# A change to a kernel

A Trainium2 kernel in Tile. Each change is traced through the code before it is run; then its result is given, and at the end why.

## The inputs

From the reference program:

~~~python
D_MODEL = 1024
BATCH = 1
SEQ = 256
DEPTH = 2
CHUNK = 64
EPS = 1e-6
ROPE_BASE = 10000.0
RET_HEADS = 4
RET_DIM = 128
RET_VDIM = 128
ATT_HEADS = 8
ATT_DIM = 64
ATT_LEFT_CHUNKS = 8
REL_CLIP = 128
REL_SIZE = CHUNK - 1 + REL_CLIP + 1
SB_HEADS = 16
SB_DIM = 64
SB_BLOCK = 128
N_EXPERTS = 16
N_GROUPS = 4
TOP_K = 2
D_EXPERT = 512
N_EVEN = (DEPTH + 1) // 2
N_ODD = DEPTH // 2
RET_W = RET_HEADS * RET_DIM
RET_VW = RET_HEADS * RET_VDIM
ATT_W = ATT_HEADS * ATT_DIM
EVEN_IN = 2 * RET_W + 2 * RET_VW + 3 * ATT_W
EVEN_MIX = RET_VW + ATT_W
EVEN_SPLITS = (RET_W, 2 * RET_W, 2 * RET_W + RET_VW, 2 * RET_W + 2 * RET_VW,
               2 * RET_W + 2 * RET_VW + ATT_W, 2 * RET_W + 2 * RET_VW + 2 * ATT_W)
SB_W = SB_HEADS * SB_DIM
ODD_IN = 3 * SB_W
HEAD_DIM = 64
ROPE_DIM = HEAD_DIM // 4
ROPE_THETA = 500000.0
Q_BLOCK = 128
FOX_HEADS = D_MODEL // (2 * HEAD_DIM)
NSA_HEADS = D_MODEL // (2 * HEAD_DIM)
NSA_KV_GROUPS = 2
NSA_HPG = NSA_HEADS // NSA_KV_GROUPS
def setup_inputs(seed=0):
    out = dict(first_inputs(seed))
    for name, value in second_inputs(seed + 1).items():
        if name != "x":
            out[name + "_2"] = value
    return out
def setup_inputs(seed=0):
    import zlib
    import numpy as np
    out = dict(_drawn_inputs(seed))
    spreads = {}
    factors = {'att_q_norm_g': 8.0,
     'att_k_norm_g': 3.837,
     'ev_cmp_pos_k_2': 29.431,
     'ev_cmp_pos_v_2': 4.089,
     'od_lambda_2': 8.0,
     'od_subln_g_2': 64.0,
     'att_rel_bias': 3.241}
    for name, (base, spread) in spreads.items():
        noise = np.random.default_rng([zlib.crc32(name.encode()), seed]).standard_normal(out[name].shape)
        drawn = base * np.exp(spread * noise) if base else spread * noise
        out[name] = __import__('jax').numpy.asarray(drawn.astype(out[name].dtype))
    for name, factor in factors.items():
        out[name] = (out[name] * factor).astype(out[name].dtype)
    return out
~~~

## The kernel

This version passes the check below. Parts that the changes do not touch are left out, as marked.

~~~python
import math
from collections import deque
from contextlib import ExitStack, contextmanager
import numpy as np
import concourse.bass as bass
import concourse.tile as tile
from concourse import mybir
from concourse._compat import with_exitstack
F32 = mybir.dt.float32
F32R = mybir.dt.float32r
BF16 = mybir.dt.bfloat16
I32 = mybir.dt.int32
# ... lines 13 to 17 left out
P = 128
# ... lines 19 to 52 left out
def shape_constants():
# ... lines 54 to 59 left out
    keep, ko = _pack([
# ... lines 61 to 67 left out
        ("before", np.tile(np.concatenate([np.arange(4)[None, :] > np.arange(4)[:, None],
                                           np.arange(4)[None, :] < np.arange(4)[:, None]], axis=1).reshape(1, 32), (P, 1))),
# ... lines 70 to 72 left out
        ("slots", np.tile(np.arange(1, 257), (P, 1))),
# ... lines 74 to 101 left out
    return {"keep": keep, "masks": masks, "first": first, "hot": np.ascontiguousarray(hot)}, ko, fo
class Net:
    def __init__(self, ctx, tc, I, C, ko, fo):
        self.tc, self.nc, self.I, self.C = tc, tc.nc, I, C
# ... lines 106 to 111 left out
        self.sp = en(tc.tile_pool(name="sp", bufs=2))
# ... lines 113 to 118 left out
        self.stream, self.split_units, self.raws, self.live, self.hold = deque(), deque(), {}, 0, False
# ... lines 120 to 135 left out
    def bank(self, shape, name="bk", dt=F32):
# ... lines 137 to 141 left out
        elif len(shape) == 4:
# ... lines 143 to 185 left out
    def plan_out(self, W, order=None):
# ... lines 187 to 208 left out
        I = self.I
# ... lines 210 to 395 left out
    def norm_cols(self, ps, hT, t, k0, A=None, B=None, act=None):
# ... lines 397 to 402 left out
        f = self.sp.tile([P, 4, P], F32, tag="e1", name="hTf")
# ... lines 404 to 447 left out
    def start(self):
        nc, I = self.nc, self.I
        self.kt = self.gp.tile([P, self.C["keep"].shape[1]], F32, name="kt")
# ... lines 451 to 462 left out
        cc = self.sp.tile([8, P], F32, tag="gt", name="cc")
        o, r, n = self.ko["inv2"]
        self.dma(cc, I["c"].rearrange("o (k p) -> (o k) p", p=P))
        self.dma(self.kt[:, 0:o + n], self.C["keep"][:, 0:o + n])
# ... lines 467 to 469 left out
    def biases(self):
        I = self.I
        v = self.sp.tile([P, P], F32, tag="e2", name="v1")
# ... lines 473 to 480 left out
    def vectors(self):
        nc, I = self.nc, self.I
        o = sum(self.ko["inv2"][::2])
        v2 = self.sp.tile([P, P], F32, tag="e2", name="v2")
        mk = self.sp.tile([P, 3 * P], F32, tag="e2", name="mk")
        small = lambda out, in_: self.tc.keep_in_program_order(nc.gpsimd.dma_start(out, in_))
        nc.vector.memset(v2, 0.0)
        self.dma(self.kt[:, o:], self.C["keep"][:, o:])
# ... lines 489 to 516 left out
    def ada(self, n):
        nc, I = self.nc, self.I
        for l, w, half in [self.ada_todo.popleft() for _ in range(n)]:
# ... lines 520 to 531 left out
            row = self.sp.tile([P, 512], F32, tag="gt", name="adarow")
# ... lines 533 to 555 left out
    def out_start(self, oT, W, ks, parts, order=None):
# ... lines 557 to 593 left out
    def add_gated(self, gate):
        V = self.nc.vector
        def done(t, ps):
            for c in range(2):
                tmp = self.sp.tile([P, 512], F32, tag="e2", name="gt2")
# ... lines 599 to 602 left out
    def post_norm(self, ps, t, gbc):
# ... lines 604 to 609 left out
        for c in range(2):
            tmp.append(self.sp.tile([P, 512], F32, tag="e2", name="gt2"))
# ... lines 612 to 626 left out
    def att_rows(self, ap, qT, kT, more=None, mask=None, scale=1.0, tag=""):
# ... lines 628 to 632 left out
        if more is not None:
            more(ps)
# ... lines 635 to 646 left out
    def p_T(self, ap, p, bufs=2):
# ... lines 648 to 659 left out
    def weights_rows(self, ap, qT, kT, more=None, mask=None, gate=None):
        V = self.nc.vector
        p, sm = self.att_rows(ap, qT, kT, more, mask)
# ... lines 663 to 676 left out
    def rel_setup(self):
        nc, I = self.nc, self.I
        hot = self.sp.tile([96, 2, 384], F32, tag="xn", name="hot", bufs=1)
        self.dma(hot, self.C["hot"].rearrange("(a p) u -> p a u", p=96))
        rb = self.sp.tile([8, 192], F32, tag="e2", name="rb")
# ... lines 682 to 686 left out
        rbT = self.sp.tile([96, 2, 8], F32, tag="gt", name="rbT")
# ... lines 688 to 691 left out
        ext = self.sp.tile([8, 384], F32, tag="gt", name="rbE")
# ... lines 693 to 695 left out
    def mixer0(self):
        nc, I = self.nc, self.I
        W = I["even_w_in"][0]
        fo = self.fo
        with self.phase("m0") as ap:
# ... lines 701 to 736 left out
            def rotated(dst):
                def evac(t, ps):
                    v = ps.rearrange("p (h two d) -> p h two d", h=4, two=2)
                    t1 = self.sp.tile([P, 4, 2, 64], F32, tag="e1", name="e1")
                    t2 = self.sp.tile([P, 4, 2, 64], F32, tag="e2", name="e2")
# ... lines 742 to 755 left out
            def normed(i, g, scale):
                def evac(t, ps):
                    sq = self.sp.tile([P, 512], F32, tag="e1", name="e1")
# ... lines 759 to 764 left out
                    qn = self.sp.tile([P, 8, 64], F32, tag="e2", name="e2")
# ... lines 766 to 801 left out
            for t in range(2):
                sq = self.sp.tile([P, 512], F32, tag="e1", name="e1")
# ... lines 804 to 807 left out
                g = self.sp.tile([P, 4, 128], F32, tag="e2", name="e2")
# ... lines 809 to 824 left out
            def scores(h):
# ... lines 826 to 828 left out
                def more(ps):
                    for i in range(2):
                        mm(ps[:, 0:128], anti, hk[:, i, 128:256], start=False, stop=False)
                        mm(ps[:, 128:384], anti, hk[:, i, :], start=False, stop=False)
                at[h] = self.weights_rows(ap, att["qk"][b:b + 64, 0, h // 2, :], att["qk"][b:b + 64, 1, h // 2, :], more, "chunk")
# ... lines 834 to 848 left out
    def moe(self, l):
        nc, I, tc = self.nc, self.I, self.tc
# ... lines 851 to 853 left out
        with self.phase(f"moe{l}", MOE_RING, True) as mp:
# ... lines 855 to 859 left out
            rwa = self.sp.tile([P, KD, NE], F32, tag="gt", name="rwa")
            rwh = mp.tile([P, KD, NE], F32R, name="rwh")
            rwl = mp.tile([P, KD, NE], F32R, name="rwl")
# ... lines 863 to 867 left out
            rb = mp.tile([NE, 1], F32, name="rb")
# ... lines 869 to 871 left out
            sc = mp.tile([P, 2, 16], F32, name="sc")
            xh = mp.tile([P, 2, D], F32R, name="xh")
            xl = mp.tile([P, 2, D], F32R, name="xl")
# ... lines 875 to 886 left out
            def scored(t):
                lg = self.sp.tile([NE, P], F32, tag="gt", name="lg")
                nc.scalar.activation(lg, pl[t], AF.Identity, bias=rb)
                self.tr(pt[:, t, :], lg)
                nc.scalar.activation(sc[:, t, :], pt[:, t, :], AF.Sigmoid)
            self.run(self.norm_tile(self.x, 0, xn, 0, hT, 0))
            logits(0)
            self.norm_rows(self.x, 1, xn, 1)
            for k0 in (0, 4):
                self.norm_cols(self.norm_turn(xn, 1, k0), hT, 1, k0)
            logits(1)
            scored(0)
            parts(0)
            parts(1)
            scored(1)
            sel = mp.tile([P, 2, 16], F32, name="sel")
            V.tensor_tensor(sel, sc, rbias.unsqueeze(1).to_broadcast([P, 2, 16]), op=ALU.add)
            def rank(val, n, nm):
                c = self.sp.tile([P, n, 4, 8], F32, tag="gt", name=nm + "c")
                own = val.unsqueeze(3).to_broadcast([P, n, 4, 4])
                other = val.unsqueeze(2).to_broadcast([P, n, 4, 4])
                V.tensor_tensor(c[:, :, :, 0:4], other, own, op=ALU.is_gt)
                V.tensor_tensor(c[:, :, :, 4:8], other, own, op=ALU.is_ge)
                m = self.k("before").rearrange("p (a b) -> p a b", a=4).unsqueeze(1).to_broadcast([P, n, 4, 8])
                V.tensor_tensor(c, c, m, op=ALU.mult)
                r = mp.tile([P, n, 4], F32, name=nm + "r")
                V.tensor_reduce(r, c, axis=AX.X, op=ALU.add)
                return r
            sel4 = sel.rearrange("p t (g e) -> p (t g) e", e=4)
            pair = mp.tile([P, 8, 6], F32, name="pair")
            V.tensor_tensor(pair[:, :, 0:3], sel4[:, :, 0:3], sel4[:, :, 1:4], op=ALU.add)
            V.tensor_tensor(pair[:, :, 3:5], sel4[:, :, 0:2], sel4[:, :, 2:4], op=ALU.add)
            V.tensor_tensor(pair[:, :, 5:6], sel4[:, :, 0:1], sel4[:, :, 3:4], op=ALU.add)
            gs = mp.tile([P, 2, 4], F32, name="gs")
            V.tensor_reduce(gs.rearrange("p t g -> p (t g)"), pair, axis=AX.X, op=ALU.max)
            re = rank(sel4, 8, "e")
            rg = rank(gs, 2, "g")
            V.tensor_scalar(re, re, 1.5, None, op0=ALU.is_lt)
            pick = mp.tile([P, 2, 16], BF16, name="pick")
            V.scalar_tensor_tensor(pick.rearrange("p t (g e) -> p (t g) e", e=4),
                                   rg.rearrange("p t g -> p (t g)").unsqueeze(2).to_broadcast([P, 8, 4]), 0.5, re,
                                   op0=ALU.is_lt, op1=ALU.mult)
            pr = self.bank([P, 2, 16], name="pr")
            ones = self.b16["ones"]
            mm(pr[:, 0, :], self.b16["lexc"], pick[:, 0, :], start=True, stop=True)
            mm(pr[:, 1, :], ones, pick[:, 0, :], start=True, stop=False)
            mm(pr[:, 1, :], self.b16["lexc"], pick[:, 1, :], start=False, stop=True)
            rk = mp.tile([P, 2, 16], F32, name="rk")
            V.scalar_tensor_tensor(rk, pr, 1.0, pick, op0=ALU.add, op1=ALU.mult)
            pc = self.bank([1, 16], name="pc")
            mm(pc, ones[:, 0:1], pick[:, 0, :], start=True, stop=False)
            mm(pc, ones[:, 0:1], pick[:, 1, :], start=False, stop=True)
            cnt = mp.tile([1, 8], F32, name="cnt")
            V.tensor_reduce(cnt, pc.rearrange("p (a b) -> p a b", b=2), axis=AX.X, op=ALU.max)
            V.tensor_tensor(cnt[:, 7:8], cnt[:, 0:1], cnt[:, 7:8], op=ALU.max)
            cnti = mp.tile([1, 8], I32, name="cnti")
            V.tensor_copy(cnti, cnt)
            cs = mp.tile([P, 2, 16], F32, name="cs")
            V.tensor_tensor(cs, sc, pick, op=ALU.mult)
            den = mp.tile([P, 2], F32, name="den")
            V.tensor_reduce(den, cs, axis=AX.X, op=ALU.add)
            V.reciprocal(den, den)
            V.tensor_tensor(cs, cs, den.unsqueeze(2).to_broadcast([P, 2, 16]), op=ALU.mult)
            ch = mp.tile([P, 2, 16], F32R, name="ch")
            cl = mp.tile([P, 2, 16], F32R, name="cl")
            self.split(cs, ch, cl)
            def hot(ps, c0, n):
                m = 2 * len(ps)
                oh = mp.tile([P, 2, m, n], F32R, tag=f"oh{m}", name="oh")
                io = slots[:, c0:c0 + n].unsqueeze(1).to_broadcast([P, m, n])
                for t in range(2):
                    e = rk[:, t, 2 * ps[0]:2 * ps[0] + m].unsqueeze(2).to_broadcast([P, m, n])
                    V.tensor_tensor(oh[:, t, :, :], e, io, op=ALU.is_equal)
                return oh.rearrange("p t e s -> p t (e s)")
            def gather(oh, hg):
                n = oh.shape[2]
                per = min(512 // n, 4)
                for b0 in range(0, KD, per):
                    ph = self.bank([P, per, n], name="ph")
                    for b in range(per):
                        for i, (t, xx) in enumerate(((0, xh), (0, xl), (1, xh), (1, xl))):
                            mm(ph[:, b, :], xx[:, t, 128 * (b0 + b):128 * (b0 + b) + 128], oh[:, t, :],
                               start=i == 0, stop=i == 3)
                    for b in range(per):
                        k = b0 + b
                        nc.scalar.activation(hg[:, k, :], ph[:, b, :], AF.Identity,
                                             scale=A[:, k:k + 1], bias=B[:, k:k + 1])
            def places(oh, p, r):
                pS = self.bank([P, 256], name="pS")
                pw = self.bank([P, 16], name="pw")
                for t in range(2):
                    self.tr(pS[:, 128 * t:128 * t + 128], oh[t].bitcast(F32))
                    mm(pw, oh[t], ch[:, t, :], start=t == 0, stop=False)
                    mm(pw, oh[t], cl[:, t, :], start=False, stop=t == 1)
                Sm = mp.tile([P, 256], F32R, tag="Sma" if r else "Sm", name="Sm", bufs=1 if r else 2)
                ws = mp.tile([P, 1], F32, tag="wsa" if r else "ws", name="ws", bufs=1 if r else 2)
                nc.scalar.copy(Sm, pS)
                m = 32 if r else 64
                for i in range(P // m):
                    e = 2 * p + i % 2
                    nc.scalar.copy(ws[m * i:m * i + m, :], pw[m * i:m * i + m, e:e + 1])
                return Sm, ws
            def up(p, W):
                if p % 2 == 0:
                    oh = hot((p, p + 1), 0, 64)
                    hg = self.sp.tile([P, KD, 256], F32, tag="xn", name="hg", bufs=1)
                    gather(oh, hg)
                    self.first = oh, hg
                oh, hg = self.first
                q = slice(128 * (p % 2), 128 * (p % 2) + 128)
                pg = self.bank([P, 512], name="pg")
                pu = self.bank([P, 512], name="pu")
                for w, pp in ((W[0], pg), (W[1], pu)):
                    for k in range(KD):
                        for j in range(2):
                            mm(pp[64 * j:64 * j + 64, :], hg[:, k, q][:, 64 * j:64 * j + 64], w[j][k // 4][:, k % 4, :],
                               start=k == 0, stop=k == KD - 1, tile_position=(0, 64 * j))
                Sm, ws = places([oh[:, t, q] for t in range(2)], p, 0)
                hd = self.sp.tile([P, 512], F32, tag="e1", name="hd")
                nc.scalar.activation(hd, pg, AF.Silu)
                V.tensor_tensor(hd, hd, pu, op=ALU.mult)
                pt = self.bank([P, 4, P], name="hT")
                for k in range(4):
                    self.tr(pt[:, k, :], hd[:, 128 * k:128 * k + 128])
                hidT = self.sp.tile([P, 4, P], F32, tag="e2", name="hidT")
                V.tensor_copy(hidT, pt)
                return hidT, Sm, ws
            def scatter(py, t, c, Sm, eh, el):
                mm(py, Sm, eh, start=True, stop=False)
                mm(py, Sm, el, start=False, stop=True)
                xs = self.x[:, t, 512 * c:512 * c + 512]
                V.tensor_tensor(xs, xs, py, op=ALU.add)
            def down(W, hidT, Sm, ws, last=False):
                eo = self.htp.tile([P, 4, 512], F32R, tag="hThi", name="eo")
                for c in range(2):
                    cs = slice(512 * c, 512 * c + 512)
                    po = self.bank([P, 512], name="po")
                    for k in range(4):
                        for j in range(2):
                            mm(po[64 * j:64 * j + 64, :], hidT[:, k, 64 * j:64 * j + 64],
                               W[2][j][k // 2][:, k % 2, cs], start=k == 0, stop=k == 3, tile_position=(0, 64 * j))
                    of = self.sp.tile([P, 512], F32, tag="gt", name="of")
                    V.scalar_tensor_tensor(of, po, ws, gate[:, cs], op0=ALU.mult, op1=ALU.mult)
                    self.split(of, eo[:, c, :], eo[:, 2 + c, :])
                    if last and c == 0:
                        self.table("natural_log_exp_and_others")
                if last:
                    self.split_ahead(PRE)
                for c in range(2):
# ... lines 1036 to 1042 stand in the diff
                pp = self.bank([P, 512], name="pgu")
                for gu in ((0, 1),) if W else ((0,), (1,)):
                    w = W[:2] if W else [weights(src, 512, p) if c in gu else None
                                         for c, src in enumerate(("exp_w_gate", "exp_w_up"))]
                    for k in range(KD):
                        for c in gu:
                            for j in range(2):
                                i = 2 * c + j
                                mm(pp[32 * i:32 * i + 32, :], hg[:, k, 32 * j:32 * j + 32], w[c][j][k // 4][:, k % 4, :],
                                   start=k == 0, stop=k == KD - 1, tile_position=(0, 32 * i))
                twice = self.sp.tile([P, 2, 2, 64], F32R, tag="gt", name="ohd")
                V.tensor_copy(twice, oh.unsqueeze(2).to_broadcast([P, 2, 2, 64]))
                Sm, ws = places([twice[:, t].rearrange("p c s -> p (c s)") for t in range(2)], p, r)
                hd = self.sp.tile([P, 512], F32, tag="gt", name="hda")
                nc.scalar.copy(hd, pp)
# ... lines 1058 to 1066 stand in the diff
                    for i in range(4):
                        j, c = i % 2, i // 2
                        mm(po[32 * i:32 * i + 32, :], hidT[:, k, 32 * j:32 * j + 32],
                           w[j][k // 2][:, k % 2, 512 * c:512 * c + 512], start=k == 0, stop=k == 3,
                           tile_position=(0, 32 * i))
                of = self.sp.tile([P, 512], F32, tag="gt", name="of")
                for c in range(2):
                    h = slice(64 * c, 64 * c + 64)
                    V.scalar_tensor_tensor(of[h, :], po[h, :], ws[h, :], gate[h, 512 * c:512 * c + 512], op0=ALU.mult,
                                           op1=ALU.mult)
                eo = self.htp.tile([P, 4, 512], F32R, tag="hThi", name="eo")
                self.split(of, eo[:, 0, :], eo[:, 1, :])
                for c in range(2):
# ... lines 1080 to 1109 stand in the diff
        V, Sc = nc.vector, nc.scalar
        mm = nc.tensor.matmul
        with self.phase("m1") as ap:
            oT = ap.tile([P, KD, S], F32R, name="oTh"), ap.tile([P, KD, S], F32R, name="oTl")
            hT = self.norm_T(self.x, *self.scale_shift(1, 0))
            part = {}
            nuinc = ap.tile([P, P], F32R, name="nuinc")
            nones = ap.tile([P, P], F32R, name="nones")
            V.tensor_copy(nuinc, self.k("nuinc"))
            V.tensor_copy(nones, self.k("nones"))
            def dense(g):
                qT = ap.tile([P, 2, S], F32, tag="qT", name="qT", bufs=2)
                kT = ap.tile([P, 2, S], F32, tag="kT", name="kT", bufs=2)
                v = ap.tile([P, 2, 256], F32, tag="v", name="v", bufs=2)
                part[g] = qT, kT, v
                yield from self.lin_rows(hT, W[:, 2048 + 256 * g:2304 + 256 * g], lambda t, ps: self.copy(v[:, t, :], ps))
                yield from self.lin_cols(hT, W[:, 256 * g:256 * g + 256],
                                         lambda b, ps: Sc.activation(qT[:, b, :], ps, AF.Copy, scale=0.125))
                yield from self.lin_cols(hT, W[:, 1024 + 256 * g:1280 + 256 * g], lambda b, ps: self.copy(kT[:, b, :], ps))
            st = {}
            def scores(i):
                if i % 4 == 0:
                    self.drain()
                    if i < 12:
                        self.todo.append(dense(i // 4 + 1))
                    else:
                        self.todo.append(self.out_start(oT, I["odd_w_out"][0], 6, [(0, 0), (0, 1), (1, 0)]))
                b, m = 64 * (i % 2), i % 4 // 2
                qT, kT, _ = part[i // 4]
                q, k = qT[b:b + 64, m, :], kT[b:b + 64, m, :]
                z = self.bank([P, 384], name="z")
                mm(z[:, 0:256], k[:, 0:128], q, start=True, stop=False)
                mm(z[:, 256:384], k[:, 128:256], q[:, 128:256], start=False, stop=False)
                self.add_mask(z, "stick")
                u = ap.tile([P, 384], F32, tag="u", name="u", bufs=4)
                V.tensor_scalar(u, z, 60.0, None, op0=ALU.min)
                Sc.activation(u, u, AF.Exp)
                Sc.activation(u, u, AF.Ln, bias=1.0)
                V.tensor_tensor(u, u, z, op=ALU.max)
                uh = ap.tile([P, 384], F32R, tag="uh", name="uh", bufs=3)
                ul = ap.tile([P, 384], F32R, tag="ul", name="ul", bufs=3)
                self.split(u, uh, ul)
                st[i] = z, uh, ul
            def sums(i):
                z, *us = st[i]
                for u in us:
                    mm(z[:, 0:256], nuinc, u[:, 0:256], start=False, stop=False, skip_group_check=True)
                    mm(z[:, 128:256], nones, u[:, 256:384], start=False, stop=False, skip_group_check=True)
                    mm(z[:, 256:384], nuinc, u[:, 256:384], start=False, stop=u is us[1], skip_group_check=True)
                a = ap.tile([P, 384], F32, tag="a", name="a", bufs=3)
                Sc.activation(a, z, AF.Exp)
                st[i] = a
            def out(i):
                b, a = 64 * (i % 2), st[i]
                if i % 2 == 0:
                    st["o"] = self.bank([P, 256], name="so")
                o, v = st["o"], part[i // 4][2]
                vs = slice(64 * (i % 4), 64 * (i % 4) + 64)
                mm(o[b:b + 64, :], v[:, 0, vs], a[:, 0:256], start=True, stop=False, tile_position=(0, b))
                mm(o[b:b + 64, 128:256], v[:, 1, vs], a[:, 256:384], start=False, stop=True, tile_position=(0, b))
                if i % 2:
                    Sc.copy(oT[0][:, i // 2, :], o)
                    V.tensor_tensor(oT[1][:, i // 2, :], o, oT[0][:, i // 2, :].bitcast(F32), op=ALU.subtract)
                    self.ready = i // 2 + 1
            self.along(self.ada(8), ADA1)
            self.run(dense(0))
            self.flush()
            self.pipe(16, (scores, sums, out), 1)
            self.drain()
            self.settle()
            self.out_end(self.add_gated(self.gate[1, 2]))
    def rope_setup(self):
        nc = self.nc
        V = nc.vector
        with self.tc.tile_pool(name="rp", bufs=1) as rp:
            pi = rp.tile([P, 2], I32, name="pi")
            nc.scalar.dma_start(pi, self.I["positions_2"].rearrange("o (t p) -> p (o t)", p=P))
            pf = rp.tile([P, 2], F32, name="pf")
            V.tensor_copy(pf, pi)
            ang = rp.tile([P, 2, 8], F32, name="ang")
# ... lines 1190 to 1214 left out
    def rope_rows(self, view, t, nh):
# ... lines 1216 to 1218 left out
        a = self.sp.tile([P, 4, nh, 8], F32, tag="e2", name="rope")
# ... lines 1220 to 1225 left out
    def mixer2(self):
        nc, I = self.nc, self.I
        V, Sc, G = nc.vector, nc.scalar, nc.gpsimd
        mm = nc.tensor.matmul
        W = I["ev_w_in_2"][0]
        with self.phase("m2") as ap:
# ... lines 1232 to 1250 left out
            def rows(c0, n, more=None):
                def evac(t, ps):
                    self.copy(R[:, t, c0 - 1536:c0 - 1536 + n], ps)
                    if more is not None:
                        more(t)
# ... lines 1256 to 1271 left out
            def prepared(t):
# ... lines 1273 to 1276 left out
                qs = self.sp.tile([P, 4, 2, 64], F32, tag="gt", name="qs")
# ... lines 1278 to 1310 left out
            def compressed():
# ... lines 1312 to 1315 left out
                pp = self.bank([P, 2, 16], name="posT")
                for i in range(2):
                    self.tr(pp[:, i, :], pos[:, i, :])
                V.tensor_copy(posT, pp)
                for i, (nm, c0) in enumerate((("k", 520), ("v", 648))):
# ... lines 1321 to 1326 left out
                    Y[nm] = self.sp.tile([P, 16, 2, 16], F32, tag="e1", name="Y")
# ... lines 1328 to 1339 left out
                for nm in "kv":
# ... lines 1341 to 1346 left out
                    part.append(self.sp.tile([P, P], F32, tag="e2", name="cpart"))
# ... lines 1348 to 1370 left out
                rep = self.sp.tile([P, 2, 4, 16], F32, tag="e2", name="rep")
# ... lines 1372 to 1430 left out
            def scores(h):
# ... lines 1432 to 1437 left out
                def more(ps):
                    sel = selr[:, h:h + 1].to_broadcast([72, P])
                    mm(ps[:, 0:128], sel, fall[:, 0:128], start=False, stop=False)
                    mm(ps[:, 128:384], sel, fall[:, 0:256], start=False, stop=False)
                at[h] = self.weights_rows(ap, fx["qk"][b:b + 64, 0, h // 2, :], fx["qk"][b:b + 64, 1, h // 2, :], more)
# ... lines 1443 to 1465 left out
    def mixer3(self):
        nc, I = self.nc, self.I
        V, Sc, G = nc.vector, nc.scalar, nc.gpsimd
        mm = nc.tensor.matmul
        W = I["od_w_in_2"][0]
        lam_init = 0.8 - 0.6 * math.exp(-0.3 * 1)
        with self.phase("m3") as ap:
# ... lines 1473 to 1487 left out
            def dense(g):
# ... lines 1489 to 1492 left out
                def rotated(dst, sc):
                    def evac(t, ps):
                        rows = self.sp.tile([P, 256], F32, tag="e1", name="e1")
# ... lines 1496 to 1570 left out
    def cross(self, l):
        nc, I = self.nc, self.I
        V, Sc = nc.vector, nc.scalar
        mm = nc.tensor.matmul
        with self.phase(f"ca{l}") as ap:
# ... lines 1576 to 1614 left out
            for t in range(2):
                oo = self.sp.tile([P, 512], F32, tag="e1", name="e1")
# ... lines 1617 to 1622 left out
    def ffn(self, l):
        nc, I = self.nc, self.I
        V, Sc = nc.vector, nc.scalar
        mm = nc.tensor.matmul
        with self.phase(f"ff{l}", 2) as ap:
# ... lines 1628 to 1632 left out
            def up(f):
                pp = self.bank([P, 2, 256], name="pgu")
                for i, W in enumerate((wg, wu)):
                    wh, wl = self.unit(W)
                    for k in range(KD):
                        self.mm3(pp[:, i, :], (wh[:, k, :], wl[:, k, :]), (hi[:, k, :], lo[:, k, :]), k == 0, k == KD - 1)
                    self.free()
                g = ap.tile([P, 256], F32, tag="g", name="g", bufs=2)
                Sc.activation(g, pp[:, 0, :], AF.Silu)
                V.tensor_tensor(g, g, pp[:, 1, :], op=ALU.mult)
# ... lines 1643 to 1646 left out
            def down(f, t):
                if t == 0:
                    act[f] += self.unit(wd)
                gh, gl, wh, wl = act[f]
                ts = slice(128 * t, 128 * t + 128)
                for c in range(2):
                    cs = slice(512 * c, 512 * c + 512)
                    self.mm3(y[t][c], (gh[:, ts], gl[:, ts]), (wh[:, 0, cs], wl[:, 0, cs]), f == 0, f == nf - 1)
                if t:
                    self.free()
            late = nf - 3
            for f in range(nf + 1):
                if f < nf:
                    up(f)
                if f:
                    down(f - 1, 0)
                    if f - 1 < late:
                        down(f - 1, 1)
            self.post_norm(y[0], 0, gbc)
            self.hold = True
            for f in range(late, nf):
                down(f, 1)
            self.post_norm(y[1], 1, gbc)
@with_exitstack
def tile_net(ctx, tc, I, C, ko, fo, out, stages=None):
    nc = tc.nc
    net = Net(ctx, tc, I, C, ko, fo)
    on = lambda s: stages is None or s in stages
# ... lines 1675 to 1691 left out
    elif on("moe1"):
# ... lines 1693 to 1719 left out
    arrays, I = {}, {}
# ... lines 1721 to 1723 left out
        I[name] = nc.dram_tensor(f"in_{name}", a.shape, mybir.dt.from_np(a.dtype), kind="ExternalInput").ap()
# ... lines 1725 to 1734 left out
~~~

## The check

Each version is built for the chip and then run in the instruction-level simulator with its race detector on. The run must end, and the outputs must be finite and agree with the reference within bounds. A version can fail by a data race, a semaphore race, a deadlock, NaN or inf, wrong values, a read of memory that it has not written, or a refusal by the build. The simulator fills memory that was never written with NaN and refuses most reads of bytes that still belong to an earlier tile. Tile gives a tile its slot at its first write; tiles of one tag take their slots in the order in which the code first writes them, while other ready work may be reordered; a deadlock over slots is found when the kernel is built. The race detector takes semaphore waits and drains, with what follows from them, as order. Queue order serves between TensorE's matmuls and transposes, except in the row-tile case below; on another engine it does not order a compute instruction's write after an earlier compute instruction's read, whatever the distance. It also counts as data races, when nothing orders them, two engines on one PSUM bank and 32-partition quadrant, reads included; two matmuls from different row tiles of one tiling mode into one bank and quadrant; and two Pool instructions in which different Q7 cores both read or both write the same 16 partitions, the cores being counted from each operand's start partition. A wait on an engine's compute instruction covers its earlier compute instructions. Most reads of SBUF or PSUM bytes last written under another tensor's name are refused, padding included.

## Change 1, to the kernel above

~~~diff
--- before.py
+++ after.py
@@ -1036,7 +1036,7 @@
                     for t in range(2):
                         scatter(self.bank([P, 512], name="py"), t, c, Sm[:, 128 * t:128 * t + 128],
                                 eo[:, c, :], eo[:, 2 + c, :])
-            def more(p, r, W):
+            def more_up(p, r, W, hidT):
                 oh = hot((p,), 32 + 32 * r, 32)
                 hg = self.sp.tile([P, KD, 64], F32, tag="e1", name="hga")
                 gather(oh, hg)
@@ -1058,9 +1058,10 @@
                 pt = self.bank([P, 4, P], name="hT")
                 for k in range(4):
                     self.tr(pt[:, k, :], hd[:, 128 * k:128 * k + 128])
-                hidT = self.sp.tile([P, 4, 64], F32, tag="gt", name="hidTa")
                 nc.scalar.activation(hidT, pt[:, :, 0:64], AF.Silu)
                 V.tensor_tensor(hidT, hidT, pt[:, :, 64:128], op=ALU.mult)
+                return Sm, ws
+            def more_down(p, W, hidT, Sm, ws):
                 po = self.bank([P, 512], name="po")
                 w = W[2] if W else weights("exp_w_down", 256, p)
                 for k in range(4):
@@ -1080,30 +1081,39 @@
                     h = slice(64 * c, 64 * c + 64)
                     for t in range(2):
                         scatter(self.bank([P, 512], name="py"), t, c, Sm[h, 128 * t:128 * t + 128], eo[h, 0, :], eo[h, 1, :])
+            def rounds(p, r, W):
+                if r < 7:
+                    with tc.If(count > 32 + 32 * r):
+                        for pp, w in ((p, W), (0, None))[:1 + (p == 7)]:
+                            hidT = self.sp.tile([P, 4, 64], F32, tag="gt", name="hidTa")
+                            Sm, ws = more_up(pp, r, w, hidT)
+                            more_down(pp, w, hidT, Sm, ws)
+                        rounds(p, r + 1, W)
             engines = (mybir.EngineType.PE, mybir.EngineType.DVE, mybir.EngineType.Activation)
             def weights(src, step, p):
                 return [[self.load(w[k0:k0 + step, :]) for k0 in range(0, w.shape[0], step)]
                         for w in (I[src][l, 2 * p], I[src][l, 2 * p + 1])]
-            def again(p, r):
-                if r < 7:
-                    with tc.If(count > 32 + 32 * r):
-                        more(p, r, W)
-                        if p == 7:
-                            more(0, r, None)
-                        again(p, r + 1)
             for p in range(8):
                 W = [weights("exp_w_gate", 512, p), weights("exp_w_up", 512, p), weights("exp_w_down", 256, p)]
                 if p:
                     count = nc.values_load(cnti[0:1, p:p + 1], min_val=0, max_val=S,
                                            engines=engines + (mybir.EngineType.SP,) * (p == 7))
                 own = up(p, W)
-                if p == 7:
+                if p == 0:
+                    down(W, *own)
+                elif p < 7:
+                    hidT = self.sp.tile([P, 4, 64], F32, tag="e2", name="hidTb")
+                    with tc.If(count > 64):
+                        Sm, ws = more_up(p, 1, W, hidT)
+                        rounds(p, 2, W)
+                    down(W, *own)
+                    with tc.If(count > 64):
+                        more_down(p, W, hidT, Sm, ws)
+                else:
                     self.turn, self.nload = [self.ring] * RING, 0
-                if p:
-                    again(p, 1)
-                if p == 7:
+                    rounds(p, 1, W)
                     self.resume()
-                down(W, *own, p == 7)
+                    down(W, *own, True)
     def mixer1(self):
         nc, I = self.nc, self.I
         W = I["odd_w_in"][0]
~~~

### Trace

1. Hunks in diff order.
 - Hunk 1 renames `more(p, r, W)` to `more_up(p, r, W, hidT)`. It keeps `hot`, `gather`, the PSUM tile `pgu`, `ohd`, `places` and `hda`. Among its tags are `oh2`, e1, gt, `Sma` and `wsa`.
 - Hunk 2 drops the inner gt tile `hidTa`. The passed `hidT` is written instead, `Sm, ws` are returned, and `more_down(p, W, hidT, Sm, ws)` starts at `po`.
 - Hunk 3 adds `rounds(p, r, W)`, which allocates `hidTa` in tag gt, calls both halves and recurses. It removes `again`. The p loop now has three cases. For p = 1..6 it allocates `hidTb` (tag e2), runs `more_up` for round 1 and then `rounds(p, 2, W)` in one If, calls `down`, and runs `more_down` in a second If. For p = 7 it runs `rounds(7, 1, W)`, `resume` and `down(..., True)`.

2. Names and arguments.
 - `more_up(pp, r, w, hidT)` matches its signature, and so does `more_up(p, 1, W, hidT)`.
 - `weights` is defined before the loop runs, so `weights("exp_w_down", 256, p)` in `more_down` resolves at call time.
 - `count` is assigned for p >= 1, and every use is at p >= 1.
 - `((p, W), (0, None))[:1 + (p == 7)]` has one entry for p < 7 and two for p = 7. The call for expert pair 0 with W None thus still happens only at p = 7, as in the removed lines.

3. Thresholds.
 - The removed `again(p, 1)` tested `count > 64`. The new If for p = 1..6 also tests 64, and `rounds(p, 2, W)` tests 96.
 - The last round is r = 6, at 224, and the recursion stops at r = 7. For p = 7, `rounds(7, 1, W)` starts at 64.
 - `hot((p,), 32 + 32 * r, 32)` covers slots 64 to 95 for r = 1, which is unchanged.
 - The two Ifs in one p iteration test the same register value, so the second is taken exactly when the first was. `hidT`, `Sm` and `ws` are therefore written whenever `more_down` reads them.

4. Tag gt, with 2 bufs in pool `sp`.
 - In `rounds`, `hidTa` is created before `ohd` and `hda`, but its first write is the Silu activation after the transposes of `hda`. The first writes are then `ohd`, `hda`, `hidTa`, `of`.
 - `ohd` was last read by the `places` matmuls, so `hidTa` can take its slot. `of` takes the slot of `hda`, whose last read is the transposes.
 - That is the order the code had before. In round 1 for p = 1..6, `hidTb` is not in gt, which only lowers the pressure.

5. Tag e2, with 2 bufs.
 - `up(p, W)` writes `hidT` (e2), which `down(W, *own)` reads later. `hidTb` is written in the first If and read in the second.
 - The question is whether a third e2 tile is written while both are alive. `rounds(p, 2, W)` uses gt for `hidTa`, and `hot`, `gather`, `places`, `more_down` and `down` name no e2 tile in the printed lines. `down` for p < 7 has `last=False`, so neither `table` nor `split_ahead` is called.
 - Two tiles fit two slots. The next `up` writes a new e2 tile once `down` has finished with the older one, and that does not depend on later code.
 - `hidTb` has shape [P, 4, 64], smaller than the tag's largest tile [P, 4, P], so there is no growth.

6. Tag e1 and hThi.
 - `hga` (e1) is last read by the matmuls into `pp` within the same `more_up`.
 - `eo` is written in each `more_down` and `down` and read by its own scatters. It never spans the new gap.

7. PSUM.
 - `pp`, `pt`, `pS` and `pw` are all consumed within `more_up`. `po` is allocated in `more_down`.
 - No bank is carried across the `down` call. The `bank` body is left out, but these lifetimes do not stretch.

8. `Sm` and `ws`. These now leave `more_up` and are read in `more_down`. Their allocation is `Sm = mp.tile([P, 256], F32R, tag="Sma" if r else "Sm", name="Sm", bufs=1 if r else 2)` and `ws = mp.tile([P, 1], F32, tag="wsa" if r else "ws", name="ws", bufs=1 if r else 2)`. With r nonzero, each tag has exactly one slot. Run for p = 1:
 - `up(1, W)` calls `places(..., p, 0)`, which uses tags `Sm` and `ws` with two bufs. They are separate from the tags in question.
 - First If, `more_up(1, 1, W, hidT)`: `places(..., p, r)` with r = 1 gives tile S1 in `Sma` and w1 in `wsa`. S1 is written by `nc.scalar.copy(Sm, pS)` and takes the only slot.
 - Next, in the same If, `rounds(1, 2, W)` opens `tc.If(count > 96)` and calls `more_up(1, 2, W, hidTa)`. `places` with r = 2 gives S2 and w2 in the same tags. The copy into S2 is its first write and needs the only `Sma` slot.
 - S1 is still to be read by `scatter(..., Sm[h, 128 * t:128 * t + 128], ...)` in `more_down(p, W, hidT, Sm, ws)`, and w1 by `ws[h, :]` there. That call is in the second If, after `down`.

9. Can the wait be satisfied by another route?
 - The slot of S1 is released only when all its accessors are done, and the matmuls in the second If are accessors.
 - Those matmuls cannot be moved ahead of the copy into S2. An If block is scheduled as one unit, so nothing from the second If can enter the first.
 - The count does not matter, because the nested If body is built as code whether or not it is taken at run time. S2 is always emitted before S1's last reader.

10. Was this order possible before? The removed `again` finished `more(p, r, W)`, scatters included, before recursing to r + 1. One slot was enough because S1's last read preceded S2's first write. For p = 7, `rounds` keeps that order, since `more_down(pp, ...)` directly follows `more_up(pp, ...)` and precedes `rounds(p, r + 1, W)`. Only p = 1..6 has the gap.

11. Remaining places.
 - `oh2` tiles from `hot((p,), ...)` are last read by `V.tensor_copy(twice, ...)` within `more_up`, so they do not span the gap.
 - The W units of p are read by `more_down` after `down` has read them. For p = 1..6 the next loads come in the following iteration, after that If in code order, so this adds no reversed wait.
 - `self.x` receives the scatters in another order, rounds 2 and up before `down` before round 1. Each is an in-place vector add tracked by Tile, and only the rounding differs.

12. Weighing. The only fault found is the one-slot pair `Sma`/`wsa`, held by round 1 across `rounds(p, 2, W)`. S2's first write waits for a release that follows S1's reads in the second If, and those reads stand behind the block that contains S2. It is certain from p = 1 on, independent of data, and would be met while the kernel is built, before any value is computed. The forecast is a deadlock over slots.

Verdict before the run: it deadlocks (chance of passing: 3 in 100).

### Result

The version deadlocked.

~~~text
DeadlockException: Deadlock detected!
Tile Sm_2306 (needed by I-2215, BassTileConditionalBlock from kernel.py::1086) is waiting for a slot of tag 'Sma' of pool 'moe0' (bufs=1); all of that tag's slots are held by Sm_2199.
If the tiles on a line above must be live at the same time, raise bufs= for their tag or give some of them another tag.
  line 1741, in kernel: with tile.TileContext(nc, schedule_with_timeline_sim=True) as tc:
~~~

## Trying a fix

Step 8 found it: `Sm_2306` is its S2, needed by the nested block at line 1086, and `Sm_2199` is S1, holding the one slot of `Sma`. `wsa` has the same fault. Round 1 needs slots apart from later rounds; the two-slot tags `Sm`/`ws` can hold it beside `own` without more space.

~~~diff
--- before.py
+++ after.py
@@ -979,6 +979,6 @@
                     mm(pw, oh[t], ch[:, t, :], start=t == 0, stop=False)
                     mm(pw, oh[t], cl[:, t, :], start=False, stop=t == 1)
-                Sm = mp.tile([P, 256], F32R, tag="Sma" if r else "Sm", name="Sm", bufs=1 if r else 2)
-                ws = mp.tile([P, 1], F32, tag="wsa" if r else "ws", name="ws", bufs=1 if r else 2)
+                Sm = mp.tile([P, 256], F32R, tag="Sma" if r > 1 else "Sm", name="Sm", bufs=1 if r > 1 else 2)
+                ws = mp.tile([P, 1], F32, tag="wsa" if r > 1 else "ws", name="ws", bufs=1 if r > 1 else 2)
                 nc.scalar.copy(Sm, pS)
                 m = 32 if r else 64
~~~

At most two `Sm`/`ws` tiles are live: `own` and round 1. Later rounds finish each `Sma`/`wsa` tile before the next. The next `up` can reuse the slot that `down` frees, and no tag grows. The remaining risk is a fault hidden behind this one, likely in how `hidTb`, `Sm` and `ws` cross from one If to another, or in the left-out `bank` and `load`. The printed order of gt tiles keeps consecutive blocks apart, so a pass is likelier. Chance of passing: 76 in 100.

The patched version deadlocked.

~~~text
DeadlockException: Deadlock detected!
Tile Sm_8422 (needed by I-8331, BassTileConditionalBlock from kernel.py::1086) is waiting for a slot of tag 'Sm' (without tag= or offset=, a tile's tag is its name) of pool 'moe0' (bufs=2); only 1 of that tag's slots is held (by Sm_8316), but this control-flow block can't start until as many are free as its body uses.
If the tiles on a line above must be live at the same time, raise bufs= for their tag or give some of them another tag.
  line 1741, in kernel: with tile.TileContext(nc, schedule_with_timeline_sim=True) as tc:
~~~

### A second try, on top of the first

The first try's cause was right, but its patch fell short. The one-slot wait for `Sma` is gone; the patch created a new one in `Sm`. The block at line 1086 is the If in `rounds`. Since the first patch only its r = 1 body uses `Sm`, and only p = 7 enters `rounds` at r = 1. That body calls `more_up` for pair 7 and then pair 0, so it first writes two `Sm` tiles. The message says that the block cannot start until as many slots are free as its body uses. It names one held slot of two, `Sm_8316`, which must be `own` of p = 7: `down(W, *own, True)` follows the block. `ws` counts alike. At p = 7 each round ends before the next, so `Sma`/`wsa` serve there; only p = 1..6 need the other tags.

~~~diff
--- before.py
+++ after.py
@@ -979,6 +979,7 @@
                     mm(pw, oh[t], ch[:, t, :], start=t == 0, stop=False)
                     mm(pw, oh[t], cl[:, t, :], start=False, stop=t == 1)
-                Sm = mp.tile([P, 256], F32R, tag="Sma" if r > 1 else "Sm", name="Sm", bufs=1 if r > 1 else 2)
-                ws = mp.tile([P, 1], F32, tag="wsa" if r > 1 else "ws", name="ws", bufs=1 if r > 1 else 2)
+                late = r > 1 or (r == 1 and p in (0, 7))
+                Sm = mp.tile([P, 256], F32R, tag="Sma" if late else "Sm", name="Sm", bufs=1 if late else 2)
+                ws = mp.tile([P, 1], F32, tag="wsa" if late else "ws", name="ws", bufs=1 if late else 2)
                 nc.scalar.copy(Sm, pS)
                 m = 32 if r else 64
~~~

For p = 1..6 the first block needs one `Sm` slot beside `own` and the one of `Sma`, which is free. At p = 7 the block needs only `Sma`/`wsa`, as it did before the change. No tag grows, and `e2` likewise asks for one slot beside `own`. What remains is a later fault, in the second expert layer or in the simulated run, where tiles cross two Ifs. The failed build had already reached p = 7, which favours a pass. Chance of passing: 80 in 100.

The patched version passed the check.

The run confirms that both slot waits are gone from the build and that the values hold; the patched version was not run on a chip. The patch cures the fault for the check and keeps the split for p = 1 to 6. It gives up an overlap: `own` of the next `up` can no longer take a second `Sm` slot while round 1 and the older `own` hold both. The `wsa`/`ws` half was not tested alone.

## Why change 1 failed

Two rules decide the case. The first comes from the code and the first message: a tag with one slot cannot hold two tiles that are live at once, and since an If is scheduled as one unit, a reader outside it cannot come between two writers inside it to free the slot for the second. Before the change, `again` ran the scatters of each round before it opened the next, so one slot was enough.

The second rule comes from the message on the first try: a control-flow block whose body first writes its tiles of a tag waits until as many slots of that tag are free as its body uses, even where its tiles are live one after another. At p = 7 the body writes two round-1 tiles. With `own` still held, two slots of `Sm` could not serve it, although at most two tiles would have been live together. Keeping p = 7 on `Sma`/`wsa`, where one slot is all that the body can use however many tiles it writes in turn, restores what that block asked for before the change, and p = 1 to 6 ask for one slot of each tag.

On a chip. The build stops while the instructions are being ordered, so no program exists and nothing reaches a chip.

The trace in hindsight. The forecast was right. Step 8 decided it, by walking p = 1 through both Ifs. Step 9 closed the escape, since nothing from the second If can enter the first. Step 10 showed that p = 7 keeps the old order.

The thresholds recount as 64, 96 and 224.

The first result confirms the `Sma` half. `wsa` has the same lifetime, but no message names it. Steps 7 and 11 rest partly on the left-out `bank` and `load`. The pass of the patched version, with the same e2, bank and weight lifetimes across the two Ifs, settles those doubts for the check.

To carry over. When a change splits a producer from its consumer and puts nested rounds of the same helper between them, count every tile the helper returns against the `bufs` of its tag, as well as the one passed in by hand. Tile schedules an If as one unit, so a reader outside it cannot come between two writers inside it to free a slot. Count also the slots that a whole If body needs for the tiles first written in it, since they must be free before it starts.
